# A change to a kernel

A Trainium2 kernel in raw Bass. Each change is traced through the code before it is run; then its result is given, and at the end why.

## The inputs

From the reference program:

~~~python
D_MODEL = 1024
BATCH = 1
SEQ = 128
DEPTH = 2
DEC_BATCH = 1
DEC_SEQ = 256
PAST_LEN = 128
GRID_W = 64
N_BRANCH = 4
BRANCH_W = D_MODEL // 4
POOL_GROUPS = 4
POOL_GC = BRANCH_W // POOL_GROUPS
POOL_WINDOWS = (2, 4, 8, 16)
DA_HEADS = 4
DA_HD = BRANCH_W // DA_HEADS
DA_D = DA_HD // 2
FT_GROUPS = 4
FT_GC = BRANCH_W // FT_GROUPS
MLA_HEADS = 4
MLA_NOPE = 64
MLA_ROPE = 32
MLA_V = 64
MLA_QK = MLA_NOPE + MLA_ROPE
Q_LORA = 192
KV_LORA = 128
FFN_HIDDEN = 2816
CONV_W = 3
ROPE_BASE = 10000.0
EPS = 1e-6
Q_BLOCK = 128
GATE_COLS = N_BRANCH * D_MODEL
POOL_COLS = BRANCH_W
DA_COLS = 3 * DA_HEADS * DA_HD
FT_COLS = BRANCH_W
MLA_COLS = Q_LORA + KV_LORA + MLA_ROPE
IN_COLS = GATE_COLS + POOL_COLS + DA_COLS + FT_COLS + MLA_COLS
IN_SPLITS = [GATE_COLS, GATE_COLS + POOL_COLS, GATE_COLS + POOL_COLS + DA_COLS,
             GATE_COLS + POOL_COLS + DA_COLS + FT_COLS]
kernel_name = 'hybrid_diffusion_prefix_trunk_step'
~~~

The reference program's inputs, by name, type and shape:

~~~text
x_prompt: float32 [1, 128, 1024]
x_sample: float32 [1, 256, 1024]
c: float32 [1, 1024]
c_ctx: float32 [1024]
cache_diff_k: float32 [1, 2, 128, 4, 64]
cache_diff_v: float32 [1, 2, 128, 4, 64]
cache_mla_ckv: float32 [1, 2, 128, 128]
cache_mla_krope: float32 [1, 2, 128, 32]
w_ada: float32 [2, 1024, 6144]
b_ada: float32 [2, 6144]
g_norm1: float32 [2, 1024]
g_norm2: float32 [2, 1024]
w_in: float32 [2, 1024, 5728]
pool_w: float32 [2, 4, 64, 64]
pool_scale: float32 [2, 256]
diff_qnorm: float32 [2, 32]
diff_knorm: float32 [2, 32]
diff_lambda: float32 [2, 4, 32]
diff_subln: float32 [2, 64]
mla_qa_norm: float32 [2, 192]
w_uq: float32 [2, 192, 384]
mla_kv_norm: float32 [2, 128]
w_ukv: float32 [2, 128, 512]
mla_qnorm: float32 [2, 96]
mla_knorm: float32 [2, 96]
w_branch: float32 [2, 4, 256, 1024]
w_out: float32 [2, 1024, 1024]
w_up: float32 [2, 1024, 5632]
conv_w: float32 [2, 3, 5632]
conv_b: float32 [2, 5632]
w_down: float32 [2, 2816, 1024]
~~~

## The kernel

This version passes the check below. Parts that the changes do not touch are left out, as marked.

~~~python
import math
from contextlib import ExitStack
import concourse.bass as bass
from concourse import mybir
F32 = mybir.dt.float32
F32R = mybir.dt.float32r
ACT = mybir.ActivationFunctionType
ALU = mybir.AluOpType
AX = mybir.AxisListType.X
P = 128
D = 1024
KD = D // P
DEPTH = 2
CTX, LAT, PAST = 128, 256, 128
GAP = 2
L0 = CTX + GAP
TOK = CTX + GAP + LAT
GRID_W = 64
HEADS = 4
HD = 64
DAD = 32
QKW = 96
NOPE, ROPE, VW = 64, 32, 64
QL, KVL = 192, 128
FFN = 2816
FB = FFN // P
EPS = 1e-6
WINDOWS = (2, 4, 8, 16)
UNIT = KD * P
SLOTS = 4
U_MIX, U_GATE, U_BR, U_OUT, U_UP, U_DN = 13, 32, 8, 8, 2 * FB, 3 * KD
G0 = U_MIX
B0 = G0 + U_GATE
O0 = B0 + U_BR
P0 = O0 + U_OUT
D0 = P0 + U_UP
UNITS = D0 + U_DN
SLOT_USES = [len(range(s, UNITS, SLOTS)) for s in range(SLOTS)]
ADA = 48
HEAD, ADA_M, ADA_S, ADA_E = 16, 32, 40, 48
HEAD_PARTS = ((0, 4), (4, 8), (8, 12), (12, 14), (14, 16))
ADA_STEP = [1, 1, 2] * 4 + [0] + [1] * 11
ADA_TAIL = 1
STRIP = 32
PREP_GATES = 8
ROPE_STEPS = (2, 4, 6, 8)
STEPS = 24
MIX = ["xa0", "xa1", "q0", "q1", "k0", "k1", "v0", "v1", "xc0", "xc1", "cq", "ckv", "cqr"]
PJ = {n: i for i, n in enumerate(("xa0", "xa1", "xc0", "xc1", "q0", "q1", "k0", "k1", "cq", "ckv", "cqr"))}
SPLIT_ORDER = (0, 1, 4, 5, 2, 3, 6, 7)
SQUARES = 5
HEAD_PARAMS = 8 + 8 + ADA
PCOL, _n = {}, 0
for _name, _w in (("g1", 8), ("g2", 8), ("b_ada", ADA), ("conv_w", 3 * 2 * FB), ("conv_b", 2 * FB),
                  ("pool_scale", 2), ("qn", 1), ("kn", 1), ("subln", 1), ("one_minus_init", 1),
                  ("lam_init", 1), ("lam", 4 * DAD), ("qa_a", 1), ("qa_b", 1), ("kvn", 1),
                  ("mqn", 1), ("mkn", 1), ("w_uq_a", HEADS * QKW), ("w_uq_b", HEADS * QKW),
# ... lines 58 to 60 left out
PW = _n
CCOL = {n: (i * P, (i + 1) * P) for i, n in enumerate(("ones", "ident", "ones32", "ones64", "rot"))}
# ... lines 63 to 65 left out
CW = 11 * P
TP_C, TP_L = 0, 4 * CTX
TF_C = TP_L + 4 * 2 * LAT
TF_L = TF_C + 2 * CTX
TW = TF_L + 2 * 2 * LAT
HC = 2 * PAST + HEADS * HD + PAST + PAST
ACT_OWN, DVE_OWN = 19, 178
class Links:
    def __init__(self, eng, sem, per_layer):
        self.eng, self.sem, self.per, self.n = eng, sem, per_layer, 0
        self.layer = 0
    def __call__(self, ins):
        self.n += 1
        return ins.then_inc(self.sem, 1)
    def wait(self, but=0):
        self.eng.wait_ge(self.sem, self.layer * self.per + self.n - but)
def program(nc, stream, ada_w, params, caches, consts, time_consts, x_in, cond,
            y_out, k_out, v_out, ckv_out, krope_out):
    ctx = ExitStack()
    with ctx:
        def tile(name, width, offset, dt=F32, parts=P):
            offset = -(-offset // 32) * 32
            return nc.alloc_sbuf_tensor_at(name, [parts, width], dt, offset=offset), offset + 4 * width
        def sem(name):
            return ctx.enter_context(nc.semaphore(name))
        def blocks(t, width=TOK):
            return t[:, :].rearrange("p (k t) -> p k t", t=width)
# ... lines 93 to 112 left out
        mod_t, o = tile("mod", ADA * 2, o)
# ... lines 114 to 130 left out
        br_t, o = tile("branch", 8 * TOK, o)
# ... lines 132 to 140 left out
        rt_t, rt_end = tile("rope_tmp", 2 * LAT, nc.sbuf_usable_end - 4 * 2 * LAT - 32)
# ... lines 142 to 145 left out
        mlo_t, o = tile("merged_lo", KD * TOK, o, F32R)
# ... lines 147 to 164 left out
        heada, headb = blocks(heada_t, UNIT), blocks(headb_t, UNIT)
        head = [heada[:, a] for a in range(8)] + [headb[:, a] for a in range(6)] + [ada[0][:, :], ada[1][:, :]]
        mod, sc1, sc2 = blocks(mod_t, 2), blocks(sc1_t, 2), blocks(sc2_t, 2)
        gated = wide_t[:, :].rearrange("p (a n t) -> p a n t", a=2, n=4)
        msum = blocks(ms_t)
        branch_hi = [brh[:, SPLIT_ORDER.index(b)] if b < 6 else ahi[:, b] for b in range(8)]
        branch_bank = [[bank_of % 7 for bank_of in range(4 * d, 4 * d + 4)] for d in range(KD)]
        ftmp = ft_t[:, :].rearrange("p (a n t) -> p a n t", a=2, n=4)
        gates = [blocks(gate_a)[:, g] if g < PREP_GATES else blocks(gate_b)[:, g - PREP_GATES]
                 for g in range(U_GATE)]
        rs = blocks(rs_t, TOK + PAST)
        exps = wide_t[:, 4 * TOK:4 * TOK + 4 * 384].rearrange("p (a m k) -> p a m k", a=2, m=2)
        pts = (pt_t[:, :], pj_t[:, PJ["cq"] * TOK:PJ["cq"] * TOK + 3 * P])
# ... lines 178 to 185 left out
        EPSC, NEGLAM, GSUB = small[:, 0:1], small[:, 1:2], small[:, 2:3]
        def pc(name, a=0, b=None, p0=0, p1=P):
            lo, hi = PCOL[name]
            return par[p0:p1, lo + a:(hi if b is None else lo + b)]
        def cc(name, p0=0, p1=P, a=0, b=None):
            lo, hi = CCOL[name]
            return cn[p0:p1, lo + a:(hi if b is None else lo + b)]
        bank = [ctx.enter_context(nc.psum_tensor(f"bank{i}", [P, 512], F32)) for i in range(8)]
        RANGES = ((0, CTX, 0), (L0, TOK, 1))
        TILES = (0, L0, L0 + P)
# ... lines 196 to 203 left out
        hi_ready, lo_ready, unit_done, ada_done = sem("hi_ready"), sem("lo_ready"), sem("unit_done"), sem("ada_done")
        act_own, dve_own, pool_own = sem("act_own"), sem("dve_own"), sem("pool_own")
        cond_exp, cond_ready, eps_ready, br_gap = sem("cond_exp"), sem("cond_ready"), sem("eps_ready"), sem("branch_gap")
        sq_ready, sq_summed, ss_done, rstd_ready, norm_full, norm_hi, norm_lo = (
            sem(n) for n in ("sq_ready", "sq_summed", "ss_done", "rstd_ready", "norm_full", "norm_hi", "norm_lo"))
        mod_read = sem("mod_read")
# ... lines 210 to 219 left out
        scores_done, nm_ready, exp_done, probs_ready, turned, turned_out, av_done, av_out = (
            sem(n) for n in ("scores_done", "negmax_ready", "exp_done", "probs_ready", "turned", "turned_out",
                             "av_done", "av_out"))
        subsq, subss, subrs, sub_out = sem("sub_sq"), sem("sub_ss"), sem("sub_rstd"), sem("sub_out")
        br_hi, br_lo = sem("branch_hi"), sem("branch_lo")
        br_done, gated_ready, merged_ready, mrg_hi, mrg_lo = (
            sem(n) for n in ("branch_done", "gated_ready", "merged_ready", "merged_hi", "merged_lo"))
        x1_ready, x2_ready = sem("x1_ready"), sem("x2_ready")
        tap1, conv_g, conv_v, mlp_tanh, mlp_full, mlp_hi, mlp_lo = (
            sem(n) for n in ("tap1", "conv_gate", "conv_val", "mlp_tanh", "mlp_full", "mlp_hi", "mlp_lo"))
        FROM = 1
        block = ctx.enter_context(nc.Block())
        @block.sync
        def _(sp):
            def load_head(a, at):
                part = next(n for n, (a0, a1) in enumerate(HEAD_PARTS) if a0 <= a < a1)
                sp.dma_start(head[a], ada_w[at, :, :].rearrange("a p n -> (a p) n")).then_inc(head_loaded[part], 16)
# ... lines 237 to 243 left out
                def load_ada(a):
                    sp.wait_ge(ada_done, l * ADA + a - 1)
                    row = l * (ADA - HEAD) + DEPTH * HEAD + a - HEAD
                    sp.dma_start(ada[a % 2][:, :], ada_w[row:row + 1, :, :].rearrange("a p n -> (a p) n")
                                 ).then_inc(ada_loaded[a % 2], 16)
                def load_unit(u, i=0):
                    sp.wait_ge(unit_done, FROM + l * UNITS + i * SLOTS + max(u - SLOTS + 1, 0))
                    row = l * UNITS + i * SLOTS + u
                    sp.dma_start(raw[u % SLOTS][:, :],
                                 stream[row:row + 1, :, :].rearrange("a p n -> (a p) n")
                                 ).then_inc(raw_loaded[u % SLOTS], 16)
                def load_params(c0, c1, done):
                    sp.dma_start(par[:, c0:c1], params[l:l + 1, :, c0:c1].rearrange("a p n -> (a p) n")).then_inc(done, 16)
# ... lines 257 to 299 left out
            for k0, k1 in ((0, 6), (6, 7), (7, 8)):
                sp.wait_ge(x2_ready, FROM + (DEPTH - 1) * KD + k1)
                sp.dma_start(y_out[:, k0 * TOK:k1 * TOK], x_t[:, k0 * TOK:k1 * TOK]).then_inc(y_stored, 16)
            sp.wait_ge(y_stored, 48)
            sp.wait_ge(stored, 16 * 4 * DEPTH)
        @block.gpsimd
        def _(pool):
            nc.gpsimd.memset(small[:, 0:1], EPS).then_inc(eps_ready, 1)
            own = Links(pool, pool_own, KD * 2 + 6)
            for l in range(DEPTH):
                own.layer = l
                own.n = 0
                def sum_squares(n):
                    at = (l * 2 + n) * SQUARES
                    pool.wait_ge(sq_ready, at + 2)
                    own(nc.gpsimd.tensor_tensor(wide[:, 0:2, :], wide[:, 0:2, :], wide[:, 2:4, :], ALU.add))
                    pool.wait_ge(sq_ready, at + 3)
                    own(nc.gpsimd.tensor_tensor(wide[:, 4, :], wide[:, 4, :], wide[:, 5, :], ALU.add))
                    own.wait(1)
                    own(nc.gpsimd.tensor_tensor(wide[:, 0, :], wide[:, 0, :], wide[:, 1, :], ALU.add))
                    own.wait()
                    nc.gpsimd.tensor_tensor(wide[:, 0, :], wide[:, 0, :], wide[:, 4, :], ALU.add).then_inc(sq_summed, 1)
                sum_squares(0)
                pool.wait_ge(da_normed, l * 4 + 4)
                pool.dma_start(k_out[l:l + 1, :, :].rearrange("a p n -> (a p) n").rearrange("p (b t) -> p b t", t=CTX),
                               pj[:, PJ["k0"]:PJ["k1"] + 1, 0:CTX]).then_inc(stored, 16)
                pool.dma_start(v_out[l:l + 1, :, :].rearrange("a p n -> (a p) n"), val[:, 0, :]).then_inc(stored, 16)
                pool.dma_start(krope_out[l:l + 1, :, :].rearrange("a p n -> (a p) n"),
                               pj[NOPE:QKW, PJ["cqr"], 0:CTX]).then_inc(stored, 16)
                pool.wait_ge(ckv_normed, l + 1)
                pool.dma_start(ckv_out[l:l + 1, :, :].rearrange("a p n -> (a p) n"),
                               pj[:, PJ["ckv"], 0:CTX]).then_inc(stored, 16)
                pool.wait_ge(stored, l * 64 + 64)
                for d in range(KD):
                    s = d % 2
                    pool.wait_ge(gated_ready, FROM + (l * KD + d + 1) * 4)
                    if d >= 2:
                        pool.wait_ge(mrg_lo, l * KD + d - 1)
                    own(nc.gpsimd.tensor_tensor(gated[:, s, 0, :], gated[:, s, 0, :], gated[:, s, 1, :], ALU.add))
                    own(nc.gpsimd.tensor_tensor(gated[:, s, 2, :], gated[:, s, 2, :], gated[:, s, 3, :], ALU.add))
                    own.wait()
                    nc.gpsimd.tensor_tensor(msum[:, s, :], gated[:, s, 0, :], gated[:, s, 2, :], ALU.add).then_inc(merged_ready, 1)
                sum_squares(1)
        @block.scalar
        def _(act):
            def A(out, in_, func, **kw):
                return nc.scalar.activation(out, in_, func, **kw)
            def logs():
                nc.scalar.preload_act_table_set("natural_log_exp_and_others")
            def tanhs():
                nc.scalar.preload_act_table_set("exp_and_others")
# ... lines 351 to 354 left out
            def square(k, n=2):
                A(wide[:, k:k + n, :], x[:, k:k + n, :], ACT.Square).then_inc(sq_ready, 1)
# ... lines 357 to 360 left out
            for l in range(DEPTH):
                own.layer = l
                own.n = 0
                def split(u, i=0):
                    s = u % SLOTS
                    act.wait_ge(raw_loaded[s], 16 * (l * SLOT_USES[s] + i + u // SLOTS + 1))
                    act.wait_ge(unit_done, FROM + l * UNITS + i * SLOTS + max(u - SLOTS + 1, 0))
                    A(whi[s][:, :], raw[s][:, :], ACT.Copy).then_inc(hi_ready, 1)
                def rstds(items, after={}):
                    for i in range(len(items) + 1):
                        if i < len(items):
                            out, ss, width, ready, (semaphore, count) = items[i]
                            act.wait_ge(semaphore, count)
                            own(A(out, ss, ACT.Ln, scale=1.0 / width, bias=EPSC[0:out.shape[0]]))
                        if i >= 1:
                            out, ready = items[i - 1][0], items[i - 1][3]
                            own.wait(1 if i < len(items) else 0)
                            A(out, out, ACT.Exp, scale=-0.5).then_inc(ready, 1)
                        if i in after:
                            after[i]()
                def norm(n):
                    shift = mod[:, 0:8, :] if n == 0 else mod[:, 24:32, :]
                    act.wait_ge(ss_done, l * 2 + n + 1)
                    own(A(rsn, bank[4][:, 0:TOK], ACT.Ln, scale=1.0 / D, bias=EPSC))
                    own.wait()
                    A(rsn, rsn, ACT.Exp, scale=-0.5).then_inc(rstd_ready, 1)
                    if n == 0:
                        split(0)
                        split(1)
                    for k in range(KD):
                        act.wait_ge(norm_full, (l * 2 + n) * KD + k + 1)
                        for a, e, c in RANGES:
                            ins = A(ahi[:, k, a:e], wide[:, k, a:e], ACT.Identity, bias=shift[:, k, c:c + 1])
                        ins.then_inc(norm_hi, 1)
# ... lines 395 to 412 left out
                def gate(g):
                    u = G0 + g
                    act.wait_ge(unit_done, FROM + l * UNITS + u + 1)
                    if g < PREP_GATES:
                        A(gates[g], bank[u % 2][:, 0:TOK], ACT.Copy).then_inc(gate_ready, 1)
                    else:
                        A(gates[g], bank[u % 2][:, 0:TOK], ACT.Tanh, scale=0.5).then_inc(gate_ready, 1)
# ... lines 420 to 476 left out
                def turn_out(i):
                    act.wait_ge(turned, l * STEPS + i + 1)
                    act.wait_ge(av_done, FROM + l * STEPS // 2 + i // 2)
                    n = P if (i // 4) % 3 == 0 else 3 * P
                    A(pts[i % 2][:, 0:n], bank[4][:, 0:n], ACT.Copy).then_inc(turned_out, 1)
                def split_branch(n):
                    b = SPLIT_ORDER[n]
                    A(branch_hi[b], br[:, b, :], ACT.Copy).then_inc(br_hi, 1)
# ... lines 485 to 573 left out
        def _(dve):
            V = nc.vector
            setup = sem("setup")
            V.memset(conds_t[:, :], 0.0).then_inc(setup, 1)
            dve.wait_ge(cond_exp, 1)
            V.tensor_scalar(condx, condx, 1.0, None, ALU.add).then_inc(setup, 1)
            dve.wait_ge(setup, 2)
            V.reciprocal(condx, condx).then_inc(setup, 1)
            dve.wait_ge(setup, 3)
            V.tensor_tensor(conds[:, :, 0:2], condx, cond_t[:, :].rearrange("p (k c) -> p k c", c=2), ALU.mult).then_inc(cond_ready, 1)
            for s in (unit_done, x1_ready, x2_ready, av_done, av_out, turned_out, mla_roped, da_roped, gated_ready,
                      mod_read):
# ... lines 586 to 590 left out
            for l in range(DEPTH):
                own.layer = l
                own.n = 0
                def split(u, i=0):
                    s = u % SLOTS
                    dve.wait_ge(hi_ready, l * UNITS + i * SLOTS + u + 1)
                    V.tensor_tensor(wlo[s][:, :], raw[s][:, :], whi[s][:, :].bitcast(F32), ALU.subtract).then_inc(lo_ready, 1)
                def low(out, full, high):
                    return V.tensor_tensor(out, full, high.bitcast(F32), ALU.subtract)
                def modulation(g, k0, k1, c0=0):
                    w = (k1 - k0) * STRIP
                    dve.wait_ge(ada_done, l * ADA + (HEAD, ADA_M, ADA_S, ADA_E)[g])
                    own.wait()
                    V.transpose(rt_t[:, 0:w], bank[7][:, c0:c0 + w]).then_inc(mod_read, 1)
                    dve.wait_ge(mod_read, FROM + 4 * l + g + 1)
                    own(V.tensor_tensor(mod[:, k0:k1, :], turned_mod[:, 0:k1 - k0, 0:2],
                                        pc("b_ada", k0, k1).unsqueeze(2).to_broadcast([P, k1 - k0, 2]), ALU.add))
                def scales(out, k0, gain):
                    own.wait()
                    own(V.scalar_tensor_tensor(out, mod[:, k0:k0 + KD, :], 1.0,
                                               pc(gain).unsqueeze(2).to_broadcast([P, KD, 2]), ALU.add, ALU.mult))
                def clear_gaps():
                    for t in (ahi, alo):
                        own(V.memset(t[:, :, CTX:L0].bitcast(F32), 0.0))
                def norm(n):
                    scale, shift = (sc1, mod[:, 0:8, :]) if n == 0 else (sc2, mod[:, 24:32, :])
                    if n == 0:
                        split(0)
                        split(1)
                        dve.wait_ge(head_par_loaded, 16 * l + 16)
                        modulation(0, 0, 16)
                        scales(sc1, 8, "g1")
                    if n == 0:
                        clear_gaps()
                    own.wait()
                    dve.wait_ge(rstd_ready, l * 2 + n + 1)
                    for k in range(KD + 1):
                        if k < KD:
                            for a, b, c in RANGES:
                                ins = V.scalar_tensor_tensor(wide[:, k, a:b], x[:, k, a:b], scale[:, k, c:c + 1],
                                                             rsn[:, a:b], ALU.mult, ALU.mult)
                            ins.then_inc(norm_full, 1)
                        if k >= 1:
                            dve.wait_ge(norm_hi, (l * 2 + n) * KD + k)
                            for a, b, c in RANGES:
                                ins = V.scalar_tensor_tensor(alo[:, k - 1, a:b], wide[:, k - 1, a:b], shift[:, k - 1, c:c + 1],
                                                             ahi[:, k - 1, a:b].bitcast(F32), ALU.add, ALU.subtract)
                            ins.then_inc(norm_lo, 1)
                norm(0)
                V.memset(br[:, :, CTX:L0], 0.0).then_inc(br_gap, 1)
# ... lines 641 to 643 left out
                own(V.tensor_tensor(lp, lam[:, :, 0, :], lam[:, :, 1, :], ALU.mult))
                own.wait()
                V.reduce_sum(small[:, 4:6], lp, AX).then_inc(lam_prod, 1)
                dve.wait_ge(lam_exp, l + 1)
# ... lines 648 to 706 left out
                def attention_out(i):
                    n, c0 = (2 if i < 12 else 6), TILES[(i // 4) % 3]
                    dve.wait_ge(av_done, FROM + (l * STEPS + i + 1) // 2)
                    V.tensor_copy(br[:, n:n + 2, c0:c0 + P],
                                  bank[5][:, 0:2 * P].rearrange("p (b t) -> p b t", b=2)).then_inc(av_out, 1)
# ... lines 712 to 725 left out
                def low_branch(n):
                    b = SPLIT_ORDER[n]
                    dve.wait_ge(br_hi, l * 8 + n + 1)
                    low(brl[:, b, :], br[:, b, :], branch_hi[b]).then_inc(br_lo, 1)
                for i in range(STEPS):
# ... lines 731 to 735 left out
                    mx, nm, su, ri = (small[:, c + 2 * q:c + 2 * q + maps] for q in range(4))
                    dve.wait_ge(scores_done, l * STEPS + i + 1)
                    for m in range(maps):
                        own(V.reduce_max(small[:, c + m:c + m + 1], bank[2 + m][:, 0:n], AX))
                    own.wait()
                    V.tensor_scalar(nm, mx, -scale, None, ALU.mult).then_inc(nm_ready, 1)
                    dve.wait_ge(exp_done, l * STEPS + i + 1)
                    own(V.reciprocal(ri, su))
                    own.wait()
                    a0 = exps[:, i % 2, 0, 0:n]
                    if maps == 2:
                        own(V.tensor_tensor(ri[:, 1:2], ri[:, 1:2], NEGLAM, ALU.mult))
                        own(V.tensor_scalar(a0, a0, ri[:, 0:1], None, ALU.mult))
                        own.wait()
                        V.scalar_tensor_tensor(a0, exps[:, i % 2, 1, 0:n], ri[:, 1:2], a0, ALU.mult, ALU.add).then_inc(probs_ready, 1)
                    else:
                        V.tensor_scalar(a0, a0, ri[:, 0:1], None, ALU.mult).then_inc(probs_ready, 1)
                    if i == 15:
                        dve.wait_ge(av_out, FROM + l * 6 + 3)
                        for b in range(2):
                            dve.wait_ge(subrs, l * 2 + b + 1)
                            r = br[:, 2 + b, :]
                            V.scalar_tensor_tensor(r, r, GSUB, wide[:, 2 + b, :], ALU.mult, ALU.mult).then_inc(sub_out, 1)
                    if i >= 1 and (i - 1) % 4 == 3:
                        attention_out(i - 1)
# ... lines 761 to 763 left out
                        low_branch(i - 3)
                    if i in ROPE_STEPS:
                        rope(ROPE_STEPS.index(i))
                    if i in (18, 19):
                        low_branch(i - 14)
                attention_out(STEPS - 1)
                modulation(2, 32, 40)
                scales(sc2, 32, "g2")
                low_branch(6)
                low_branch(7)
                def merged_low(d):
                    dve.wait_ge(mrg_hi, l * KD + d + 1)
                    V.scalar_tensor_tensor(mlo[:, d, :], msum[:, d % 2, :], 0.5, mhi[:, d, :].bitcast(F32),
                                           ALU.mult, ALU.subtract).then_inc(mrg_lo, 1)
                for d in range(KD):
                    for n in range(4):
                        if n < 3:
                            dve.wait_ge(br_done, (l * KD + d) * 3 + n + 1)
                        else:
                            dve.wait_ge(unit_done, FROM + l * UNITS + B0 + d + 1)
                        if d >= 2:
                            dve.wait_ge(merged_ready, l * KD + d - 1)
                        V.scalar_tensor_tensor(gated[:, d % 2, n, :], gates[n * KD + d], 1.0,
                                               bank[branch_bank[d][n]][:, 0:TOK],
                                               ALU.add, ALU.mult).then_inc(gated_ready, 1)
                    split(B0 + d + 2)
                    if d >= 1:
                        merged_low(d - 1)
                merged_low(KD - 1)
                def residual(d, b, gate0, done):
                    for a, e, c in RANGES:
                        ins = V.scalar_tensor_tensor(x[:, d, a:e], bank[b][:, a:e], mod[:, gate0 + d, c:c + 1], x[:, d, a:e],
                                                     ALU.mult, ALU.add)
                    ins.then_inc(done, 1)
                for d in range(KD):
                    split(O0 + d + 2)
                    dve.wait_ge(unit_done, FROM + l * UNITS + O0 + d + 1)
                    residual(d, d % 4, 16, x1_ready)
                clear_gaps()
                split(P0 + 2)
                norm(1)
                modulation(3, 40, 48, 256)
                for i in range(FB // 2):
                    for j in range(2):
                        u = P0 + 2 * j
# ... lines 809 to 811 left out
                        for m in range(2):
# ... lines 813 to 815 left out
                            own(V.scalar_tensor_tensor(f[:, m, 1:TOK], b[:, 0:TOK - 1], pc("conv_w", col, col + 1),
                                                       f[:, m, 1:TOK], ALU.mult, ALU.add))
                            own.wait()
                            V.scalar_tensor_tensor(f[:, m, 0:TOK - 1], b[:, 1:TOK], pc("conv_w", 4 * FB + col, 4 * FB + col + 1),
                                                   f[:, m, 0:TOK - 1], ALU.mult, ALU.add).then_inc((conv_g, conv_v)[m], 1)
                        dve.wait_ge(mlp_tanh, p + 1)
                        own(V.scalar_tensor_tensor(f[:, 2, :], f[:, 2, :], 1.0, f[:, 0, :], ALU.add, ALU.mult))
                        own.wait()
                        dve.wait_ge(conv_v, FROM + p + 2)
                        V.scalar_tensor_tensor(f[:, 3, :], f[:, 2, :], 0.5, f[:, 1, :], ALU.mult, ALU.mult).then_inc(mlp_full, 1)
                        split(u + 4, i)
                        dve.wait_ge(mlp_hi, p + 1)
                        low(glo[:, i * 2 + j, :], f[:, 3, :],
                            ghi[:, i * 2 + j, :]).then_inc(mlp_lo, 1)
                for d in range(KD):
                    for u in range(3 * d, 3 * d + 3):
                        if u + 3 < U_DN:
                            split(D0 + u + 3)
                    dve.wait_ge(unit_done, FROM + l * UNITS + D0 + 3 * d + 3)
                    residual(d, d % 4, 40, x2_ready)
                assert own.n == DVE_OWN, own.n
        @block.tensor
        def _(pe):
            T = nc.tensor
            def modulate(w, a):
                n, c0, k = 2 * P, 2 * P * (a // KD % 2), a % KD
                for strip in range(4):
                    p0 = STRIP * strip
                    ins = T.matmul(bank[7][p0:p0 + STRIP, c0:c0 + n], conds[:, k, :], w[:, strip * n:(strip + 1) * n],
                                   start=k == 0, stop=k == KD - 1)
                ins.then_inc(ada_done, 1)
            pe.wait_ge(cond_ready, 1)
            pe.wait_ge(ones_loaded, 16)
            for l in range(DEPTH):
                def unit_ready(u, i=0):
                    pe.wait_ge(hi_ready, l * UNITS + i * SLOTS + u + 1)
                    pe.wait_ge(lo_ready, l * UNITS + i * SLOTS + u + 1)
                def dense(out, u, ws, hi, lo, first=True, last=True):
                    s = u % SLOTS
                    n = len(ws)
                    for k, w in enumerate(ws):
                        T.matmul(out, wb[s][0][:, w, :], hi[k], start=first and k == 0, stop=False)
                        T.matmul(out, wb[s][0][:, w, :], lo[k], start=False, stop=False)
                        ins = T.matmul(out, wb[s][1][:, w, :], hi[k], start=False, stop=last and k == n - 1)
                    return ins
                HI = [ahi[:, k, :] for k in range(KD)]
                LO = [alo[:, k, :] for k in range(KD)]
                def pair(u, b, hi, lo, wait):
                    unit_ready(u)
                    unit_ready(u + 1)
                    for k in range(KD):
                        wait(k)
                        for q in range(2):
                            ins = dense(bank[b + q][:, 0:TOK], u + q, [k], hi[k:k + 1], lo[k:k + 1], k == 0, k == KD - 1)
                            if k == KD - 1:
                                ins.then_inc(unit_done, 1)
                def ada_units(a0, a1):
                    for a in range(a0, a1):
                        pe.wait_ge(ada_loaded[a % 2], 16 * (l * ((ADA - HEAD) // 2) + (a - HEAD) // 2 + 1))
                        modulate(ada[a % 2], a)
                def square_sums(n):
                    out, at = bank[4][:, 0:TOK], (l * 2 + n) * SQUARES
                    pe.wait_ge(sq_summed, l * 2 + n + 1)
                    T.matmul(out, cc("ones"), wide[:, 0, :], start=True, stop=False)
                    pe.wait_ge(sq_ready, at + SQUARES - 1)
                    T.matmul(out, cc("ones"), wide[:, KD - 2, :], start=False, stop=False)
                    pe.wait_ge(sq_ready, at + SQUARES)
                    T.matmul(out, cc("ones"), wide[:, KD - 1, :], start=False, stop=True).then_inc(ss_done, 1)
                pe.wait_ge(mod_read, FROM + 4 * l)
                for n, (a0, a1) in enumerate(HEAD_PARTS):
                    pe.wait_ge(head_loaded[n], (l + 1) * 16 * (a1 - a0))
                    for a in range(a0, a1):
                        modulate(head[a], a)
                    if n == 0:
                        square_sums(0)
                pair(0, 0, HI, LO, lambda k: pe.wait_ge(norm_lo, l * 2 * KD + k + 1))
                def values(u):
                    unit_ready(u)
                    unit_ready(u + 1)
                    half = KD // 2
                    for t, c0 in enumerate(TILES):
                        if t != 1:
                            pe.wait_ge(mix_out, l * U_MIX + u - 1 + t // 2)
                        out = bank[(u + t // 2) % 2][:, (t % 2) * 2 * P:(t % 2) * 2 * P + 2 * P]
                        for k in range(KD):
                            h, lw = ahi[:, k, c0:c0 + P], alo[:, k, c0:c0 + P]
                            wh, wl = wv[(u + k // half) % SLOTS]
                            T.matmul(out, h, wh[:, k % half, :], start=k == 0, stop=False)
                            T.matmul(out, h, wl[:, k % half, :], start=False, stop=False)
                            ins = T.matmul(out, lw, wh[:, k % half, :], start=False, stop=k == KD - 1)
                            if t == 2 and k in (half - 1, KD - 1):
                                ins.then_inc(unit_done, 1)
                for u in range(2, U_MIX):
                    if MIX[u] == "v0":
                        values(u)
                    elif MIX[u] in PJ:
                        unit_ready(u)
                        pe.wait_ge(mix_out, l * U_MIX + u - 1)
                        dense(bank[u % 2][:, 0:TOK], u, range(KD), HI, LO).then_inc(unit_done, 1)
                def gate(g):
                    u = G0 + g
                    unit_ready(u)
                    if g < 2:
                        pe.wait_ge(mix_out, (l + 1) * U_MIX)
                    else:
                        pe.wait_ge(gate_ready, l * U_GATE + g - 1)
                    dense(bank[u % 2][:, 0:TOK], u, range(KD), HI, LO).then_inc(unit_done, 1)
                pe.wait_ge(consts_loaded, 16)
                for i in range(4):
# ... lines 925 to 929 left out
                pe.wait_ge(psq, l * 7 + 7)
                pe.wait_ge(mod_read, FROM + 4 * l + 1)
                T.matmul(bank[7][:, 0:TOK], cc("ones"), wide[:, 6, :], start=True, stop=True).then_inc(pss, 1)
                gate(0)
# ... lines 934 to 960 left out
                def latent_values(t):
                    src = ca[:, 512:512 + PAST] if t == 3 else pj[:, PJ["ckv"], TILES[t]:TILES[t] + P]
                    return T.matmul(bank[3][:, (t % 2) * 256:(t % 2) * 256 + 256].rearrange("p (h c) -> p h c", h=HEADS),
                                    src, wk[:, :, NOPE:], start=True, stop=True)
# ... lines 965 to 1039 left out
                def turn(i):
                    pe.wait_ge(probs_ready, l * STEPS + i + 1)
                    pe.wait_ge(turned_out, FROM + l * STEPS + i)
                    n = 1 if (i // 4) % 3 == 0 else 3
                    for k in range(n):
                        ins = T.transpose(bank[4][:, k * P:(k + 1) * P], exps[:, i % 2, 0, k * P:(k + 1) * P], cc("ident"))
                    ins.then_inc(turned, 1)
                def weigh(i):
                    qt, h0 = (i // 4) % 3, i % 4 - 1
                    pe.wait_ge(turned_out, FROM + l * STEPS + i + 1)
                    if h0 == 0:
                        pe.wait_ge(av_out, FROM + l * 6 + i // 4)
                    blocks_of = (0,) if qt == 0 else (1, 2, 3)
                    for k, t in enumerate(blocks_of):
                        for h in (h0, h0 + 1):
                            out = bank[5][(h % 2) * HD:(h % 2) * HD + HD, (h // 2) * P:(h // 2) * P + P]
                            hs = slice(h * HD, (h + 1) * HD)
                            if i >= 12:
                                v = vm[:, t, hs]
                            elif t < 3:
                                v = val[:, t, hs]
                            else:
                                v = ca[:, 256 + h * HD:256 + (h + 1) * HD]
                            ins = T.matmul(out, v, pt[h % 2][:, k, :], start=k == 0, stop=k == len(blocks_of) - 1)
                    ins.then_inc(av_done, 1)
                def rotate(i):
                    t, h = (qm, km)[i // 2], 2 * (i % 2)
                    pe.wait_ge(uk_normed, (l + 1) * 5)
                    pe.wait_ge(mla_roped, FROM + l * 4 + i)
                    T.matmul(bank[6][NOPE:QKW, :].rearrange("p (b t) -> p b t", b=2), cc("rot", 0, QKW, NOPE, QKW),
                             t[0:QKW, h:h + 2, L0:TOK], start=True, stop=True).then_inc(mrot_done, 1)
                for i in range(STEPS):
# ... lines 1072 to 1085 left out
                    if i == 13:
                        pe.wait_ge(mod_read, FROM + 4 * l + 2)
                    ada_units(HEAD + sum(ADA_STEP[:i]), HEAD + sum(ADA_STEP[:i + 1]))
                ada_units(HEAD + sum(ADA_STEP), HEAD + sum(ADA_STEP) + ADA_TAIL)
                turn(STEPS - 1)
                def branch(d, n):
                    use = 4 * d + n
                    if use >= 7:
                        pe.wait_ge(gated_ready, FROM + l * KD * 4 + use - 6)
                    else:
                        semaphore, count = ((gate_ready, (l + 1) * U_GATE), (gate_ready, (l + 1) * U_GATE),
                                            (exp_done, (l + 1) * STEPS), (exp_done, (l + 1) * STEPS),
                                            (turned_out, FROM + (l + 1) * STEPS), (av_out, FROM + (l + 1) * 6),
                                            (subrs, (l + 1) * 2))[use]
                        pe.wait_ge(semaphore, count)
                    pe.wait_ge(br_lo, l * 8 + (2, 6, 4, 8)[n])
                    ins = dense(bank[branch_bank[d][n]][:, 0:TOK], B0 + d, (2 * n, 2 * n + 1),
                                branch_hi[2 * n:2 * n + 2], [brl[:, 2 * n, :], brl[:, 2 * n + 1, :]])
                    ins.then_inc(br_done if n < 3 else unit_done, 1)
                unit_ready(B0)
                for n in range(3):
                    branch(0, n)
                weigh(STEPS - 1)
                branch(0, 3)
                for d in range(1, KD):
                    unit_ready(B0 + d)
                    for n in range(4):
                        branch(d, n)
                MH = [mhi[:, k, :] for k in range(KD)]
                ML = [mlo[:, k, :] for k in range(KD)]
                pair(O0, 0, MH, ML, lambda k: pe.wait_ge(mrg_lo, l * KD + k + 1))
                for d in range(2, KD):
                    unit_ready(O0 + d)
                    if d >= SLOTS:
                        pe.wait_ge(x1_ready, FROM + l * KD + d - SLOTS + 1)
                    dense(bank[d % 4][:, 0:TOK], O0 + d, range(KD), MH, ML).then_inc(unit_done, 1)
                square_sums(1)
                ada_units(HEAD + sum(ADA_STEP) + ADA_TAIL, ADA_E)
                pair(P0, 0, HI, LO, lambda k: pe.wait_ge(norm_lo, (l * 2 + 1) * KD + k + 1))
                for j in range(2, SLOTS):
                    unit_ready(P0 + j)
                    dense(bank[j][:, 0:TOK], P0 + j, range(KD), HI, LO).then_inc(unit_done, 1)
                for i in range(U_UP // SLOTS - 1):
                    for j in range(SLOTS):
                        unit_ready(P0 + SLOTS + j, i)
                        pe.wait_ge((conv_g, conv_v)[j % 2], FROM + l * FB + i * 2 + 2 + j // 2)
                        dense(bank[j][:, 0:TOK], P0 + j, range(KD), HI, LO).then_inc(unit_done, 1)
                for i in range(2):
                    for d in range(4):
                        pe.wait_ge(x2_ready, FROM + l * KD + i * (d + 1))
                        for q in range(3):
# ... lines 1137 to 1139 left out
                            n = min(KD, FB - k0)
                            pe.wait_ge(mlp_lo, FROM + 1 + l * FB + k0 + n)
                            dense(bank[d][:, 0:TOK], u, range(n), [ghi[:, k0 + k, :] for k in range(n)],
                                  [glo[:, k0 + k, :] for k in range(n)], first=q == 0, last=q == 2).then_inc(unit_done, 1)
def _constants():
    import numpy as np
    f = np.float32
    cn = np.zeros((P, CW), f)
    def put(name, a):
        cn[:a.shape[0], CCOL[name][0]:CCOL[name][0] + a.shape[1]] = a
# ... lines 1150 to 1163 left out
    for name, fn in (("cos", np.cos), ("sin", np.sin)):
        rows = fn((t // GRID_W).astype(f)[None, :] * inv[:, None])
        cols = fn((t % GRID_W).astype(f)[None, :] * inv[:, None])
        put(name, np.tile(np.concatenate([rows, rows, cols, cols]), (4, 1)))
# ... lines 1168 to 1184 left out
def kernel(**inputs):
# ... lines 1186 to 1190 left out
    def units(a, n):
        k = a.shape[0] // P
        return a.reshape(k, P, n, P).transpose(2, 1, 0, 3).reshape(n, P, k * P)
# ... lines 1194 to 1197 left out
    for l in range(DEPTH):
# ... lines 1199 to 1219 left out
        own = DEPTH * HEAD + l * (ADA - HEAD)
        ada[l * HEAD:(l + 1) * HEAD] = m[:HEAD]
        ada[own:own + ADA - HEAD] = m[HEAD:]
        def put(name, a):
            a = np.asarray(a)
            par[l, :a.shape[0], PCOL[name][0]:PCOL[name][0] + a.shape[1]] = a
# ... lines 1226 to 1231 left out
        put("qn", np.tile(w["diff_qnorm"][l], 4)[:, None])
        put("kn", np.tile(w["diff_knorm"][l], 4)[:, None])
        put("subln", np.tile(w["diff_subln"][l], 2)[:, None])
# ... lines 1235 to 1264 left out
    args = {k: nc.dram_tensor(k, v.shape, F32, kind="ExternalInput").ap() for k, v in arrays.items()}
    args |= {k: nc.dram_tensor(k, v, F32, kind="ExternalOutput").ap() for k, v in outs.items()}
# ... lines 1267 to 1277 left out
~~~

## The check

Each version is built for the chip and then run in the instruction-level simulator with its race detector on. The run must end, and the outputs must be finite and agree with the reference within bounds. A version can fail by a data race, a semaphore race, a deadlock, NaN or inf, wrong values, a read of memory that it has not written, or a refusal by the build. The simulator fills memory that was never written with NaN and refuses most reads of bytes that still belong to an earlier tile. The race detector takes semaphore waits and drains, with what follows from them, as order. Queue order serves between TensorE's matmuls and transposes, except in the row-tile case below; on another engine it does not order a compute instruction's write after an earlier compute instruction's read, whatever the distance. It also counts as data races, when nothing orders them, two engines on one PSUM bank and 32-partition quadrant, reads included; two matmuls from different row tiles of one tiling mode into one bank and quadrant; and two Pool instructions in which different Q7 cores both read or both write the same 16 partitions, the cores being counted from each operand's start partition. A wait on an engine's compute instruction covers its earlier compute instructions. Most reads of SBUF or PSUM bytes last written under another tensor's name are refused, padding included.

## Change 1, to the kernel above

~~~diff
--- before.py
+++ after.py
@@ -48,6 +48,9 @@
 MIX = ["xa0", "xa1", "q0", "q1", "k0", "k1", "v0", "v1", "xc0", "xc1", "cq", "ckv", "cqr"]
 PJ = {n: i for i, n in enumerate(("xa0", "xa1", "xc0", "xc1", "q0", "q1", "k0", "k1", "cq", "ckv", "cqr"))}
 SPLIT_ORDER = (0, 1, 4, 5, 2, 3, 6, 7)
+BRANCH = [(d, n) for d in range(2) for n in range(3)] + [(0, 3), (1, 3)] + [(d, n) for d in range(2, KD) for n in range(4)]
+BRANCH_BANK = [(0, 1, 3, 6, 2, 4, 5)[use % 7] for use in range(len(BRANCH))]
+MERGED_AT = [BRANCH.index((d, 3)) + 1 for d in range(KD)]
 SQUARES = 5
 HEAD_PARAMS = 8 + 8 + ADA
 PCOL, _n = {}, 0
@@ -168,7 +171,7 @@
         gated = wide_t[:, :].rearrange("p (a n t) -> p a n t", a=2, n=4)
         msum = blocks(ms_t)
         branch_hi = [brh[:, SPLIT_ORDER.index(b)] if b < 6 else ahi[:, b] for b in range(8)]
-        branch_bank = [[bank_of % 7 for bank_of in range(4 * d, 4 * d + 4)] for d in range(KD)]
+        branch_bank = [BRANCH_BANK[BRANCH.index((d, n))] for d in range(KD) for n in range(4)]
         ftmp = ft_t[:, :].rearrange("p (a n t) -> p a n t", a=2, n=4)
         gates = [blocks(gate_a)[:, g] if g < PREP_GATES else blocks(gate_b)[:, g - PREP_GATES]
                  for g in range(U_GATE)]
@@ -332,7 +335,7 @@
                 pool.wait_ge(stored, l * 64 + 64)
                 for d in range(KD):
                     s = d % 2
-                    pool.wait_ge(gated_ready, FROM + (l * KD + d + 1) * 4)
+                    pool.wait_ge(gated_ready, FROM + l * KD * 4 + MERGED_AT[d])
                     if d >= 2:
                         pool.wait_ge(mrg_lo, l * KD + d - 1)
                     own(nc.gpsimd.tensor_tensor(gated[:, s, 0, :], gated[:, s, 0, :], gated[:, s, 1, :], ALU.add))
@@ -767,27 +770,25 @@
                     if i in (18, 19):
                         low_branch(i - 14)
                 attention_out(STEPS - 1)
-                modulation(2, 32, 40)
-                scales(sc2, 32, "g2")
                 low_branch(6)
                 low_branch(7)
                 def merged_low(d):
                     dve.wait_ge(mrg_hi, l * KD + d + 1)
                     V.scalar_tensor_tensor(mlo[:, d, :], msum[:, d % 2, :], 0.5, mhi[:, d, :].bitcast(F32),
                                            ALU.mult, ALU.subtract).then_inc(mrg_lo, 1)
-                for d in range(KD):
-                    for n in range(4):
-                        if n < 3:
-                            dve.wait_ge(br_done, (l * KD + d) * 3 + n + 1)
-                        else:
-                            dve.wait_ge(unit_done, FROM + l * UNITS + B0 + d + 1)
-                        if d >= 2:
-                            dve.wait_ge(merged_ready, l * KD + d - 1)
-                        V.scalar_tensor_tensor(gated[:, d % 2, n, :], gates[n * KD + d], 1.0,
-                                               bank[branch_bank[d][n]][:, 0:TOK],
-                                               ALU.add, ALU.mult).then_inc(gated_ready, 1)
-                    split(B0 + d + 2)
-                    if d >= 1:
+                for d, n in BRANCH:
+                    if n == 0:
+                        split(B0 + d + 2)
+                    if n < 3:
+                        dve.wait_ge(br_done, (l * KD + d) * 3 + n + 1)
+                    else:
+                        dve.wait_ge(unit_done, FROM + l * UNITS + B0 + d + 1)
+                    if d >= 2:
+                        dve.wait_ge(merged_ready, l * KD + d - 1)
+                    V.scalar_tensor_tensor(gated[:, d % 2, n, :], gates[n * KD + d], 1.0,
+                                           bank[branch_bank[4 * d + n]][:, 0:TOK],
+                                           ALU.add, ALU.mult).then_inc(gated_ready, 1)
+                    if n == 3 and d >= 1:
                         merged_low(d - 1)
                 merged_low(KD - 1)
                 def residual(d, b, gate0, done):
@@ -799,6 +800,9 @@
                     split(O0 + d + 2)
                     dve.wait_ge(unit_done, FROM + l * UNITS + O0 + d + 1)
                     residual(d, d % 4, 16, x1_ready)
+                    if d == 0:
+                        modulation(2, 32, 40)
+                        scales(sc2, 32, "g2")
                 clear_gaps()
                 split(P0 + 2)
                 norm(1)
@@ -1089,28 +1093,25 @@
                 ada_units(HEAD + sum(ADA_STEP), HEAD + sum(ADA_STEP) + ADA_TAIL)
                 turn(STEPS - 1)
                 def branch(d, n):
-                    use = 4 * d + n
+                    use = BRANCH.index((d, n))
                     if use >= 7:
                         pe.wait_ge(gated_ready, FROM + l * KD * 4 + use - 6)
                     else:
                         semaphore, count = ((gate_ready, (l + 1) * U_GATE), (gate_ready, (l + 1) * U_GATE),
-                                            (exp_done, (l + 1) * STEPS), (exp_done, (l + 1) * STEPS),
-                                            (turned_out, FROM + (l + 1) * STEPS), (av_out, FROM + (l + 1) * 6),
-                                            (subrs, (l + 1) * 2))[use]
+                                            (exp_done, (l + 1) * STEPS), (subrs, (l + 1) * 2),
+                                            (exp_done, (l + 1) * STEPS), (turned_out, FROM + (l + 1) * STEPS),
+                                            (av_out, FROM + (l + 1) * 6))[use]
                         pe.wait_ge(semaphore, count)
                     pe.wait_ge(br_lo, l * 8 + (2, 6, 4, 8)[n])
-                    ins = dense(bank[branch_bank[d][n]][:, 0:TOK], B0 + d, (2 * n, 2 * n + 1),
+                    ins = dense(bank[branch_bank[4 * d + n]][:, 0:TOK], B0 + d, (2 * n, 2 * n + 1),
                                 branch_hi[2 * n:2 * n + 2], [brl[:, 2 * n, :], brl[:, 2 * n + 1, :]])
                     ins.then_inc(br_done if n < 3 else unit_done, 1)
-                unit_ready(B0)
-                for n in range(3):
-                    branch(0, n)
-                weigh(STEPS - 1)
-                branch(0, 3)
-                for d in range(1, KD):
-                    unit_ready(B0 + d)
-                    for n in range(4):
-                        branch(d, n)
+                for d, n in BRANCH:
+                    if n == 0:
+                        unit_ready(B0 + d)
+                    branch(d, n)
+                    if (d, n) == (1, 0):
+                        weigh(STEPS - 1)
                 MH = [mhi[:, k, :] for k in range(KD)]
                 ML = [mlo[:, k, :] for k in range(KD)]
                 pair(O0, 0, MH, ML, lambda k: pe.wait_ge(mrg_lo, l * KD + k + 1))
~~~

### Trace

1. Hunks in order.
- Constants: `BRANCH` gives (0,0..2), (1,0..2), (0,3), (1,3), then d = 2..7 in order. `BRANCH_BANK` gives banks 0,1,3,6,2,4,5 repeating by use. `MERGED_AT` is 7, 8, 12, 16, ..., 32.
- `branch_bank` becomes a flat list indexed by 4d+n.
- Pool: the `gated_ready` count for merging.
- DVE: `modulation(2, 32, 40)` and its `scales` leave their place. The gating loop follows `BRANCH`, and `split(B0 + d + 2)` moves from after the four gatings of d to before (d,0).
- DVE: the modulation and scales land after `residual(0)`, touching bank 7, `rt_t`, `mod`, `sc2`.
- PE: first-use guards permuted, `weigh(STEPS - 1)` placed after (1,0), `BRANCH` order used.

2. Are the new bank guards matched to banks? Uses 0..6 hold banks 0,1,3,6,2,4,5. The guards are gate_ready twice, exp_done, subrs, exp_done, turned_out, av_out. Each bank keeps the semaphore it had. For use 7 and later, the wait is gated_ready use-6, which is the count reached by the gating of use-7, the former user of that bank. DVE gates in the same order. Bank 6 at use 3 now comes before `br_lo` 8, so are the rope reads ordered? Branch (0,1) has already waited for br_lo 6. `low_branch(5)` is issued at i=19, after the last rope at i=8, so that wait covers them.

3. Counts in DVE and Pool. br_done goes 1,2,3 for d=0 and 4,5,6 for d=1, then 7 for (2,0); PE posts in that order. unit_done comes from (0,3), then (1,3). Pool d=0 waits for 7 gatings and needs uses 0,1,2,6; d=1 waits for 8 and needs 3,4,5,7; d=2 waits for 12; d=7 waits for 32. DVE overwrites gated slot 0 at (2,0) after merged_ready 1. The gated_ready counts hold in layer 1 too, with 32 added.

4. Does `weigh(23)` now wait for something behind itself? PE needs unit_ready(B0+1) before (1,0), hence before weigh(23). DVE's old loop begins its splits at B0+2, and nothing printed between the step loop and it splits a unit. DVE's split(B0+1) therefore lies before `attention_out(STEPS - 1)`. It waits on ACT's hi_ready, so ACT's split cannot sit behind that av_out either, or the passing code would stop. (0,3) needs br_lo 8, which follows weigh(23); PE has issued weigh(23) earlier. No cycle there. exps, overlapped by gated slot 1, was last read by turn(23), earlier on PE than (1,0), whose br_done DVE awaits. Closed.

5. Moved modulation(2). It reads bank 7 columns 0:256 on DVE. PE's next bank-7 writes are `ada_units(HEAD + sum(ADA_STEP) + ADA_TAIL, ADA_E)`, that is a = 44..47. They follow `square_sums(1)`, which waits for sq_ready of the last square. That square reads x block 7, written by residual(7), which DVE issues after modulation(2). The exact ACT wait is left out, but the operand needs it. The earlier ada units through a=43 precede weigh(23) on PE, covered by attention_out's av_done wait. `sc2` is still written before norm(1), which opens with `own.wait()`. The total of own links stays the same.

6. Moved split: slot safety. At (d,0) DVE splits B0+d+2 into the slot of B0+d-2. ACT's split waits for unit_done through that unit, and DVE waits for hi_ready. For d=4, unit B0+2 must be done; DVE has by then gated all of d=3, so PE is not held. The last split is B0+9 = O0+1 at (7,0), and the residual loop continues with O0+2. All units are covered.

7. Did anything rely on the split coming after the gatings? ACT's loop is left out. If ACT splits B0+3 only after the merged_hi of d=0, then DVE at (1,0) waits for hi_ready while ACT waits for merged_ready, which needs gating (0,3), now behind the split. That would hang, but the printed lines do not show ACT's order. It stays possible.

8. What orders the output projection behind the last gatings? After use 31 PE runs `pair(O0, 0, MH, ML, lambda k: pe.wait_ge(mrg_lo, l * KD + k + 1))`. It writes banks 0 and 1 at k=0 with start. The last seven uses: 25 bank 2, 26 bank 4, 27 bank 5, 28 = (7,0) bank 0, 29 = (7,1) bank 1, 30 bank 3, 31 bank 6. So DVE reads of banks 0 and 1 at uses 28 and 29 must be finished.
Waits available to PE:
- branch(7,3), use 31: gated_ready 25, covers use 24.
- unit_ready(O0): split(B0+8), now issued before (6,0), covers use 23.
- unit_ready(O0+1): lo_ready of split(B0+9). Before the change it followed gating (7,3), so it covered all 32 gatings. Now it is issued at (7,0), before use 28, so it covers up to use 27.
- k=0: mrg_lo l*8+1, from `merged_low(0)`, issued after (1,3). It covers nothing late.

9. Could hi_ready for O0+1 restore the order? Only if ACT's split(B0+9) followed something needing gatings 28 and 29, such as merged_hi(7), which needs all 32. But DVE itself waits for that hi_ready before issuing gating 28, so such an ACT order would hang rather than order. In a run that proceeds, hi_ready for O0+1 cannot depend on gating 28. Nothing orders PE's first matmul into bank 0, quadrants 0..3, after DVE's read of bank 0 at use 28; the same goes for bank 1 and use 29. The Trainium skill's PSUM page makes a TensorE write against a VectorE read of one bank and quadrant a collision; here the write would also overwrite the branch result.

10. Banks 2 and 3 for O0+2 and O0+3: the pair ends with mrg_lo l*8+8, after all gatings, so these close.

11. Weighing. Step 8 is a missing order in every run that gets that far, in layer 0 already. Step 7 would come earlier, as a hang, but rests on an unseen ACT order. The forecast is a data race on PSUM banks 0 and 1 between pair(O0) and the gatings of d=7.

Verdict before the run: it fails with a data race (chance of passing: 4 in 100).

### Result

The version failed with a data race.

~~~text
PsumBankConflict: PSUM bank conflict (core 0): PE WRITE(bank0) and the earlier DVE READ(bank0) both use PSUM bank 0, partitions 0-31, and nothing orders them: the earlier instruction is DVE instruction #328 and engine PE is only synchronized with DVE instructions through #327.
Prior Instruction I-3669 : DVE TensorScalarPtr wait:S[merged_ready]>=6 out=[dt.float32@wide_69_set+1544:[[3088, 128], [1, 386]]] in=[dt.float32@gates_a_77_set+2702:[[3088, 128], [1, 386]], 1, dt.float32@bank0_set:[[512, 128], [1, 386]]] op0=AluOpType.add reverse0=False op1=AluOpType.mult reverse1=False apply_transpose=False is_tensor_scalar_addr=False is_scalar_tensor_tensor=True is_tensor_tensor_scan=False negate_second_output=False  update:S[gated_ready]++1
Current Instruction I-7603 :  PE Matmult wait:S[merged_lo]>=1 out=[dt.float32@bank0_set:[[512, 128], [1, 386]]] in=[dt.float32r@merged_hi_94_set:[[3088, 128], [1, 386]], dt.float32r@w_hi1_57_set:[[1024, 128], [1, 128]]] start_tensor_calc=True stop_tensor_calc=False tile_size=(128, 128) tile_position=(0, 0) 
~~~

## Trying a fix

Steps 8 and 9 found this fault. DVE #328, with merged_ready>=6 and gates_a offset 2702 = 7*386, is gating (7,0) on bank0; PE's merged_lo>=1 matmul opens pair(O0). PE needs gated_ready 30 before it, covering bank 1 too; moving the split back would undo the change.

~~~diff
--- before.py
+++ after.py
@@ -1115,4 +1115,5 @@
                 MH = [mhi[:, k, :] for k in range(KD)]
                 ML = [mlo[:, k, :] for k in range(KD)]
+                pe.wait_ge(gated_ready, FROM + l * KD * 4 + BRANCH.index((KD - 1, 1)) + 1)
                 pair(O0, 0, MH, ML, lambda k: pe.wait_ge(mrg_lo, l * KD + k + 1))
                 for d in range(2, KD):
~~~

The count is 29 + 1 = 30 plus the usual offset, so DVE's reads of banks 0 and 1 precede the pair. Both gatings need only branches already issued, so no cycle arises. Banks 2 and 3 stay behind merged_lo 8. The remaining risk is the moved modulation: its scratch tile rope_tmp might overlap live data through left-out layout lines, or its bank 7 read might lack an order. That is less likely than a pass. Chance of passing: 82 in 100.

The patched version failed with a data race.

~~~text
RaceCondition: Single-core race (core 0)
WRITE(rope_tmp_91) without proper synchronization with prior op READ(merged_lo_95) which is PE instruction #1774, but this WRITE is only synchronized with PE instructions through #1772.
Prior Instruction I-7657 :  PE Matmult out=[dt.float32@bank1_set:[[512, 128], [1, 386]]] in=[dt.float32r@merged_lo_95_set+2702:[[3088, 128], [1, 386]], dt.float32r@w_hi2_60_set+896:[[1024, 128], [1, 128]]] start_tensor_calc=False stop_tensor_calc=False tile_size=(128, 128) tile_position=(0, 0) 
Current Instruction I-3690 : DVE StreamTranspose wait:S[dve_own]>=107 out=[dt.float32@rope_tmp_91_set:[[512, 128], [1, 256]]] in=[dt.float32@bank7_set:[[512, 128], [1, 256]]]  update:S[mod_read]++1
~~~

### A second try, on top of the first

The first fault is gone, and one that it hid now shows. The DVE transpose into rope_tmp, in modulation(2, 32, 40), overlaps merged_lo block 7 (2702 = 7*386), which PE #1774 reads for bank1; DVE is ordered only through PE #1772. The change put the modulation after residual(0), when unit_done covers O0 alone; O0+1 to O0+7 still read merged_lo, so the write would also spoil their operand. Step 5 checked bank 7 and missed this overlap. The write has to follow the last output projection, which residual(7) awaits; a wait at d == 0 would not serve, since PE needs later splits and residuals. After the loop, the last square no longer orders the bank 7 read before PE's a = 44..47, so PE must wait for mod_read.

~~~diff
--- before.py
+++ after.py
@@ -801,7 +801,6 @@
                     dve.wait_ge(unit_done, FROM + l * UNITS + O0 + d + 1)
                     residual(d, d % 4, 16, x1_ready)
-                    if d == 0:
-                        modulation(2, 32, 40)
-                        scales(sc2, 32, "g2")
+                modulation(2, 32, 40)
+                scales(sc2, 32, "g2")
                 clear_gaps()
                 split(P0 + 2)
@@ -1123,4 +1122,5 @@
                     dense(bank[d % 4][:, 0:TOK], O0 + d, range(KD), MH, ML).then_inc(unit_done, 1)
                 square_sums(1)
+                pe.wait_ge(mod_read, FROM + 4 * l + 3)
                 ada_units(HEAD + sum(ADA_STEP) + ADA_TAIL, ADA_E)
                 pair(P0, 0, HI, LO, lambda k: pe.wait_ge(norm_lo, (l * 2 + 1) * KD + k + 1))
~~~

residual(7) waits for the unit_done of O0+7, so every merged_lo read precedes the transpose. The third mod_read of the layer is modulation 2's; it needs ada_done 40, posted long before, and the DVE instructions ahead of it, whose last residual waits for the unit_done of O0+7, which PE issues before the new wait, so the new PE wait closes no cycle. Own-link totals and the order before norm(1) stay. The risk left is an overlap or a parameter reload in left-out lines; modulation(3) already uses rope_tmp shortly afterwards, which makes that unlikely. Chance of passing: 87 in 100.

The patched version passed the check.

The run confirms both orders together; the `mod_read` wait was not tested alone, and the patched version was not run on a chip. That the last square no longer orders the bank 7 read rests on ACT's left-out wait. The patch cures both races. It gives up the modulation's overlap with output projections O0+1 to O0+7 and holds PE's a = 44..47 behind it. "Moving the split back would undo the change" goes too far: that restores one line. "The write has to follow the last output projection" is too strict: its old place, ahead of the layer's first `merged_low`, would serve as well.

## Why change 1 failed

Before the change, `split(B0 + d + 2)` at d = 7 followed the gating of (7,3), so `unit_ready(O0 + 1)` waited for a DVE instruction behind all 32 gatings. That placement protected banks 0 and 1.

The code decides the missing order. The Trainium skill's PSUM page makes a TensorE write beside a VectorE read of one bank and quadrant a collision with wrong data, so a chip would be harmed when the two overlap. The matmul could also overwrite the branch product before it is read.

The second fault follows another rule: the bytes that a scratch tile shares with a live operand may be written only before that operand's data or after the last read of them. `modulation(2, 32, 40)` used to stand ahead of every `merged_low` of its layer, so its scratch use came before that layer's operand was written. The second message supplies the overlap, since the layout lines are left out.

The trace in hindsight. Step 8 decided the first race, and step 9 ruled out the other order: the early split leaves `unit_ready(O0 + 1)` covering gatings only up to use 27, while bank 0 is read at use 28. Step 1 listed `rt_t` among what the moved modulation touches, but step 5 followed only bank 7, `sc2` and the own links and did not look for tiles placed over `rt_t`, and there the second race lay.

Step 4 (place of `split(B0+1)`), step 5 (ACT's wait before the last square) and step 7 rested on left-out lines. The first result settles step 7's hang for layer 0, since the run got past (7,0). The patched version keeps the early split and ends, so it has no such hang in either layer.

To carry over. When a change moves an instruction that increments a semaphore ahead of others on its engine, list every wait on that increment and check which of the accesses it now precedes, here reads of PSUM banks, it had covered only because it was issued after them. When a change moves a write to a scratch tile, check also which live tiles share its bytes at the new place.
